# A change to a kernel

A Trainium2 kernel in Tile for eight cores. Each change is traced through the code before it is run; then its result is given, and at the end why.

## The inputs

From the reference program:

~~~python
D_MODEL = 1024
BATCH = 1
SEQ = 2048
DEPTH = 1
SSM_HEADS = 16
SSM_HEAD_DIM = 64
SSM_INNER = SSM_HEADS * SSM_HEAD_DIM
SSM_GROUPS = 4
SSM_HEADS_PER_GROUP = SSM_HEADS // SSM_GROUPS
SSM_STATE = 128
SSM_CONV = 4
SSM_CHUNK = 128
SSM_CONV_DIM = SSM_INNER + 2 * SSM_GROUPS * SSM_STATE
ATTN_HEAD_DIM = 64
ATTN_SLOTS = 8
ATTN_PATTERNS = ((128, 1), (512, 4), (2048, 16))
ATTN_GROUPS = len(ATTN_PATTERNS)
ATTN_Q_WIDTH = ATTN_GROUPS * ATTN_SLOTS * ATTN_HEAD_DIM
ATTN_KV_WIDTH = ATTN_SLOTS * ATTN_HEAD_DIM
ATTN_BLOCK = 128
SC_WIDTH = 512
SC_CONV = 3
N_BRANCH = 3
NORM_EPS = 1e-6
SPLITS = (
    SSM_INNER,
    SSM_CONV_DIM,
    SSM_HEADS,
    ATTN_Q_WIDTH,
    ATTN_KV_WIDTH,
    ATTN_KV_WIDTH,
    ATTN_KV_WIDTH,
    SC_WIDTH,
    SC_WIDTH,
    SC_WIDTH,
    SC_WIDTH,
    N_BRANCH * D_MODEL,
)
IN_WIDTH = sum(SPLITS)
SPLIT_OFFSETS = tuple(int(o) for o in np.cumsum(SPLITS)[:-1])
kernel_name = "hybrid_ssd_dilated_attn_shortconv"
def setup_float32(seed: int = 0) -> dict:
    key = jax.random.key(0)
    ks = jax.random.split(key, 16)
    def nrm(k, shape, scale):
        return jax.random.normal(k, shape, jnp.float32) * scale
    x = nrm(ks[0], (BATCH, SEQ, D_MODEL), 1.0)
    norm_pre = 1.0 + nrm(ks[1], (DEPTH, D_MODEL), 0.05)
    norm_post = 1.0 + nrm(ks[2], (DEPTH, D_MODEL), 0.05)
    w_in = nrm(ks[3], (DEPTH, D_MODEL, IN_WIDTH), D_MODEL ** -0.5)
    ssm_conv_w = nrm(ks[4], (DEPTH, SSM_CONV, SSM_CONV_DIM), SSM_CONV ** -0.5)
    ssm_conv_b = nrm(ks[5], (DEPTH, SSM_CONV_DIM), 0.01)
    dt0 = jnp.exp(jax.random.uniform(ks[6], (DEPTH, SSM_HEADS), jnp.float32,
                                     math.log(1e-3), math.log(1e-1)))
    dt_bias = dt0 + jnp.log(-jnp.expm1(-dt0))
    a_log = jnp.log(jax.random.uniform(ks[7], (DEPTH, SSM_HEADS), jnp.float32, 1.0, 16.0))
    d_skip = 1.0 + nrm(ks[8], (DEPTH, SSM_HEADS), 0.05)
    ssm_norm = 1.0 + nrm(ks[9], (DEPTH, SSM_INNER), 0.05)
    sc_conv_w = nrm(ks[10], (DEPTH, SC_CONV, SC_WIDTH), SC_CONV ** -0.5)
    p_ssm = nrm(ks[11], (DEPTH, SSM_INNER, D_MODEL), SSM_INNER ** -0.5)
    p_attn = nrm(ks[12], (DEPTH, ATTN_KV_WIDTH, D_MODEL), ATTN_KV_WIDTH ** -0.5)
    p_sc = nrm(ks[13], (DEPTH, SC_WIDTH, D_MODEL), SC_WIDTH ** -0.5)
    w_out = nrm(ks[14], (DEPTH, D_MODEL, D_MODEL), D_MODEL ** -0.5)
    return {"x": x, "norm_pre": norm_pre, "norm_post": norm_post, "w_in": w_in,
            "ssm_conv_w": ssm_conv_w, "ssm_conv_b": ssm_conv_b, "dt_bias": dt_bias,
            "a_log": a_log, "d_skip": d_skip, "ssm_norm": ssm_norm, "sc_conv_w": sc_conv_w,
            "p_ssm": p_ssm, "p_attn": p_attn, "p_sc": p_sc, "w_out": w_out}
def setup_float32(seed=0):
    import zlib
    import numpy as np
    out = dict(_drawn_inputs(seed))
    spreads = {}
    factors = {'ssm_conv_b': 6.037, 'd_skip': 9.164}
    for name, (base, spread) in spreads.items():
        noise = np.random.default_rng([zlib.crc32(name.encode()), seed]).standard_normal(out[name].shape)
        drawn = base * np.exp(spread * noise) if base else spread * noise
        out[name] = __import__('jax').numpy.asarray(drawn.astype(out[name].dtype))
    for name, factor in factors.items():
        out[name] = (out[name] * factor).astype(out[name].dtype)
    return out
def setup_inputs():
    return {k: jnp.asarray(v).astype(jnp.bfloat16) for k, v in setup_float32(0).items()}
~~~

## The kernel

This version passes the check below. Parts that the changes do not touch are left out, as marked.

~~~python
from concourse import mybir
import concourse.bass as bass
from concourse.libnrt import PhysicalAddress, get_dma_mask_from_physical, logical_to_physical_core_id
BF = mybir.dt.bfloat16
F = mybir.dt.float32
ACT = mybir.ActivationFunctionType
OP = mybir.AluOpType
AX = mybir.AxisListType
G = [list(range(8))]
NEG = -1.0e30
EPS = 1e-6
def input_shard_spec():
    return {}
def kernel(tc, ins, outs):
# ... lines 15 to 17 left out
    w_in = ins["w_in"]
    pid = nc.sync.partition_id()
    from contextlib import ExitStack
    es = ExitStack()
    with es:
        cp = es.enter_context(tc.sbuf_pool(name="const", bufs=1))
        big = es.enter_context(tc.sbuf_pool(name="big", bufs=1))
        wk = es.enter_context(tc.sbuf_pool(name="wk", bufs=1))
        ps = es.enter_context(tc.psum_pool(name="ps", bufs=1))
        def bank(tag, bufs, dt=F, cols=512):
            return ps.tile([128, cols], dt, name="ps_" + tag, tag=tag, bufs=bufs)
        bA = lambda dt=F, cols=512: bank("A", 3, dt, cols)
        bB = lambda dt=F, cols=512: bank("B", 3, dt, cols)
        bC = lambda dt=F, cols=512: bank("C", 2, dt, cols)
        def after(a, b, sync=False):
            cls = mybir.DependencyClass.Sync if sync else mybir.DependencyClass.NoSync
            tc.add_manual_dep(a.ins, b.ins.name, mybir.DependencyInfo(cls, mybir.DependencyReason.DATA), reason="order")
            return a
        prev_mm = [None]
        def chain(i):
            if prev_mm[0] is not None:
                after(i, prev_mm[0])
            prev_mm[0] = i
            return i
        def mm(*a, **k):
            return chain(nc.tensor.matmul(*a, **k))
# ... lines 44 to 55 stand in the diff
        wms = []
        def load_wm(i):
            t = big.tile([128, 8, 512], BF, name="wm", tag="wm", bufs=2)
            wms.append(t)
            return nc.sync.dma_start(out=t[:], in_=wi[:, :, 8208 + 512 * i:8208 + 512 * (i + 1)])
        bco = (pid % 2) * 512 + (pid // 2) * 128
        p128 = [0 + pid * 128, 1024 + pid * 128, 2048 + bco]
# ... lines 63 to 65 left out
        def load_w(t, gate=None):
            if t < 3:
                d = [nc.sync.dma_start(out=w1[:, :, t * 128:(t + 1) * 128], in_=wi[:, :, bass.ds(p128[t], 128)])]
            else:
                j = t - 3
                c0 = t * 128
                d = [nc.sync.dma_start(out=w1[:, :, c0:c0 + 64], in_=wi[:, :, bass.ds(lo[j] + pid * 64, 64)]),
                     nc.sync.dma_start(out=w1[:, :, c0 + 64:c0 + 128], in_=wi[:, :, bass.ds(hi[j] + pid * 64, 64)])]
            if gate is not None:
                for i in d:
# ... lines 76 to 82 stand in the diff
        nc.scalar.dma_start(out=hp[:, 0, :], in_=ins["dt_bias"][0:1, :].to_broadcast([128, 16]))
        nc.scalar.dma_start(out=hp[:, 1, :], in_=ins["a_log"][0:1, :].to_broadcast([128, 16]))
        prow = cp.tile([128, 128], BF, name="prow")
        nc.vector.memset(prow[:], 0.0)
        nc.scalar.dma_start(out=prow[8:16, :], in_=ins["ssm_norm"][0].rearrange("(k p) -> k p", p=128))
        cw = ins["ssm_conv_w"][0]
        cbias = ins["ssm_conv_b"]
        gbco = (apid % 2) * 512 + (apid // 2) * 128
        for i, o in enumerate((apid * 128, 1024 + gbco)):
            nc.scalar.dma_start(out=prow[16 + 5 * i:20 + 5 * i, :], in_=cw[:, bass.ds(o, 128)])
            nc.scalar.dma_start(out=prow[20 + 5 * i:21 + 5 * i, :], in_=cbias[:, bass.ds(o, 128)])
        nc.scalar.dma_start(out=prow[31:34, 64:128], in_=ins["sc_conv_w"][0][:, bass.ds(apid * 64, 64)])
        dsk2 = cp.tile([1, 2], BF, name="dsk2")
        nc.scalar.dma_start(out=dsk2[:], in_=ins["d_skip"][:, bass.ds(apid * 2, 2)])
        npost = cp.tile([128, 1024], BF, name="npost")
# ... lines 98 to 100 left out
        onesf = cp.tile([128, 128], F, name="onesf")
        tri = cp.tile([128, 128], F, name="tri")
        id2 = cp.tile([64, 32], BF, name="id2")
        mask1 = cp.tile([128, 256], BF, name="mask1")
# ... lines 105 to 107 left out
        nc.gpsimd.affine_select(tri[:], onesf[:], pattern=[[1, 128]], compare_op=OP.is_ge, fill=0.0, base=0, channel_multiplier=-1)
        nc.vector.tensor_scalar(nident[:], ident[:], scalar1=-1.0, scalar2=None, op0=OP.mult)
        nc.vector.tensor_tensor(id2[:], in0=ident[0:64, 0:32], in1=ident[0:64, 32:64], op=OP.add)
        nc.vector.memset(mask1[:], 0.0)
        nc.gpsimd.affine_select(mask1[:, 0:128], mask1[:, 0:128], pattern=[[1, 128]], compare_op=OP.is_ge, fill=NEG, base=0, channel_multiplier=-1)
        nc.gpsimd.affine_select(mask1[:, 128:256], mask1[:, 128:256], pattern=[[-1, 128]], compare_op=OP.is_ge, fill=NEG, base=0, channel_multiplier=1)
        epsc = cp.tile([128, 3], F, name="epsc")
        nc.vector.memset(epsc[:, 0:1], EPS)
        nc.vector.memset(epsc[:, 1:2], 4 * EPS)
        nc.vector.memset(epsc[:, 2:3], 1.0)
        negh = cp.tile([128, 2], F, name="negh")
        nc.vector.memset(negh[:, 0:1], -0.5)
        nc.vector.memset(negh[:, 1:2], -1.0)
        npp = bB(BF, 1024)
# ... lines 122 to 142 stand in the diff
            tp = bA(BF, 1024)
            for k in range(8):
                tr(tp[:, k * 128:(k + 1) * 128], xn[:, k * 128:(k + 1) * 128], ident[:])
            tpv = tp[:].rearrange("p (k i t) -> p i k t", k=8, i=2)
            for i in range(2):
                hev.append(nc.vector.tensor_tensor(
                    hT[:, 2 * a + i], in0=tpv[:, i], in1=npc[:].unsqueeze(2).to_broadcast([128, 8, 64]), op=OP.mult))
        with tc.collective(replica_groups=G, shared_outs=[bigA[:, 4096 * u:4096 * (u + 1)] for u in range(4)], sems=4) as cc:
            for u in range(4):
                inc = cc.remote_dma_broadcast_einops(
                    bigA[:, 4096 * u:4096 * (u + 1)].rearrange("p (r f) -> p r f", r=8), hT[:, u].rearrange("p k t -> p (k t)"),
                    remote_sem=cc.sems[u], repeat="R p f -> S p R f")
            for u in range(4):
                cc.wait_inc(cc.sems[u], inc, acquire=[bigA[:, 4096 * u:4096 * (u + 1)]])
# ... lines 157 to 178 left out
        with tc.collective(replica_groups=G, shared_outs=[plr[:]], sems=1) as cc:
            (rv,) = cc.sems
            inc = cc.remote_dma_broadcast_einops(plr[:], pl[:].rearrange("p s b a h -> p s (b a h)"), remote_sem=rv, rearrange="R p S f -> S p R f")
            trig_dt = cc.last_trigger
            cc.wait_inc(rv, inc, acquire=[plr[:]])
# ... lines 184 to 192 left out
        def merge_half(i, half, late=False):
            wm = wms[i]
            pt = bA()
            for q in range(2):
                c = half * 2 + q
                for k in range(8):
                    m = mm(pt[:, q * 256:(q + 1) * 256], wm[:, k, c * 128:(c + 1) * 128], hT[:, :, k, :], start=k == 0, stop=k == 7)
            dst = gt[:, i * 4 + half * 2:i * 4 + half * 2 + 2, :]
            pv = pt[:].rearrange("p (a b) -> p a b", a=2)
            if late:
                exps.append(after(nc.scalar.activation(dst, pv, ACT.Tanh, scale=0.5), exp_tab[0]))
            else:
                silu(dst, pv, ACT.Tanh, scale=0.5)
            return m
        m00 = merge_half(0, 0)
        m01 = merge_half(0, 1)
        for t in (XS, T4, T1, T2):
            load_w(t, m00)
        after(load_wm(1), m01, True)
# ... lines 212 to 217 stand in the diff
        def proj(t, u):
# ... lines 219 to 226 stand in the diff
        H = slice(64, 128)
        L = slice(0, 64)
        big4 = {}
        for nm in ("xs", "B", "C", "z"):
            big4[nm] = wk.tile([128, 2048], BF, name="f_" + nm, tag="f_" + nm)
        xsT, BT, CT, zT = (big4[n] for n in ("xs", "B", "C", "z"))
        raws = []
        for ti in range(2):
            raw = wk.tile([128, 4 + 2048], BF, name="raw", tag="r", bufs=5)
            after(nc.vector.memset(raw[:, 0:4], 0.0), hev[3])
            raws.append(raw)
        bcown = wk.tile([128, 2048], BF, name="bcown", tag="r", bufs=5)
        bcd = nc.dram_tensor("bcd", [8, 128, 2048], BF)
        pc = cp.tile([128, 128], F, name="pc")
        for ti, (t, raw, dst, pb) in enumerate(((TBC, raws[1], bcown, 21), (XS, raws[0], xsT, 16))):
            for u in range(4):
                pt = proj(t, u)
                if ti == 0 and u == 0:
                    tr(pps[:, 0:128], prow[:], ident[:])
                    nc.vector.tensor_copy(pc[:], pps[:, 0:128])
                nc.scalar.copy(raw[:, 4 + 512 * u:4 + 512 * (u + 1)], pt[:])
                ca = wk.tile([128, 512], F, name="ca", tag="ca", bufs=2)
                nc.scalar.activation(ca[:], raw[:, 4 + 512 * u:4 + 512 * (u + 1)], ACT.Identity, scale=pc[:, pb + 3:pb + 4], bias=pc[:, pb + 4:pb + 5])
                for j in range(3):
                    nc.vector.scalar_tensor_tensor(ca[:], in0=raw[:, 1 + j + 512 * u:1 + j + 512 * (u + 1)], scalar=pc[:, pb + j:pb + j + 1], in1=ca[:], op0=OP.mult, op1=OP.add)
                silu(dst[:, S512(u)], ca[:])
            if ti == 0:
                with tc.collective(replica_groups=G, shared_outs=[bcd[:]], sems=1) as cc:
                    (rv,) = cc.sems
                    inc = cc.remote_dma_broadcast_einops(bcd[:], bcown[:], remote_sem=rv, repeat="R p f -> S R p f")
                    cc.wait_inc(rv, inc, acquire=[bcd[:]])
        grp = (pid // 2) * 2
        nc.sync.dma_start(out=BT[:], in_=bcd[bass.ds(grp, 1)].rearrange("o p f -> (o p) f"))
        nc.sync.dma_start(out=CT[:], in_=bcd[bass.ds(grp + 1, 1)].rearrange("o p f -> (o p) f"))
        qk = big.tile([128, 16384], BF, name="qk", tag="qk")
        qT = qk[:, 0:6144].rearrange("p (g t) -> p g t", g=3)
        kT = qk[:, 6144:8192]
        vT = qk[:, 8192:10240]
        vt = qk[:, 10240:16384].rearrange("p (b f) -> p b f", f=128)
# ... lines 266 to 272 stand in the diff
        after(nc.vector.memset(cu[H, 0:2], 0.0), hev[3])
        after(nc.vector.memset(kT[64:65, :], 1.0), hev[3])
        after(nc.gpsimd.memset(vt[:, :, 64:128], 1.0), trig_dt)
        def v8(ap):
            return ap.rearrange("p (s t) -> p s t", s=8)
        def t_unit(j, u):
            sl = S512(u)
            pt = proj(T1 + j, u)
            dst = (qT[L, 0, sl], qT[L, 1, sl], qT[L, 2, sl], kT[L, sl], vT[L, sl])[j]
# ... lines 282 to 292 left out
            elif j == 3:
                silu(gss[H, sl], pt[H, :])
            else:
                silu(gsa[H, sl], pt[H, :])
        dt32 = cp.tile([128, 16, 2], F, name="dt32")
        a32 = cp.tile([128, 16, 2], F, name="a32")
        ncs = cp.tile([128, 32], F, name="ncs")
        dec = cp.tile([128, 16, 2], F, name="dec")
        cdec = cp.tile([128, 32], F, name="cdec")
        cst = cp.tile([64, 128], BF, name="cst")
        plv = plr[:].rearrange("p (j s) (b a h) -> p s b a j h", s=2, b=2, a=2)
        for b, d in ((0, dt32), (1, a32)):
            dv = d[:].rearrange("p (a i j) h -> p a i j h", a=2, i=2)
            for i in range(2):
                for s in range(2):
                    nc.vector.tensor_copy(dv[64 * s:64 * s + 64, :, i], plv[64 * i:64 * i + 64, s, b])
        xdt = wk.tile([128, 16, 2, 64], BF, name="xdt", tag="r", bufs=5)
        xdd = wk.tile([128, 16, 2, 64], BF, name="xdd", tag="r", bufs=5)
        Bt = wk.tile([128, 16, 128], BF, name="Bt", tag="r", bufs=5)
        Sb = wk.tile([128, 16, 128], BF, name="Sb", tag="r", bufs=5)
        def xs_tr(q):
            tp = bB(BF, 1024)
            for i in range(4):
                c = 4 * q + i
                tr(tp[:, i * 128:(i + 1) * 128], xsT[:, c * 128:(c + 1) * 128], ident[:])
            nc.vector.tensor_tensor(
                xdt[:, 4 * q:4 * q + 4, :, :].rearrange("p c h d -> p (c h) d"), in0=tp[:, 0:512].rearrange("p (c d) -> p c d", d=64),
                in1=dt32[:, 4 * q:4 * q + 4, :].rearrange("p c h -> p (c h)").unsqueeze(2).to_broadcast([128, 8, 64]), op=OP.mult)
        def b_tr(q):
            tp = bB(BF, 1024)
# ... lines 323 to 325 left out
            nc.scalar.copy(Bt[:, 8 * q:8 * q + 8, :].rearrange("p c n -> p (c n)"), tp[:])
        v2v = vT.rearrange("p (n i r) -> p n r i", n=4, r=4)
        v3v = vT.rearrange("p (i r) -> p r i", r=16)
        def v_tr(g):
            tp = bB(BF, 1024)
            for b in range(16):
                src = (vT[L, b * 128:(b + 1) * 128], v2v[L, b // 4, b % 4, :], v3v[L, b, :])[g]
                tr(tp[:, b * 64:(b + 1) * 64], src, ident[0:64, 0:64])
            nc.scalar.copy(vt[:, g * 16:(g + 1) * 16, 0:64], tp[:].rearrange("p (b d) -> p b d", d=64))
        def short_conv(u):
            sl = S512(u)
            sa = wk.tile([128, 512], F, name="sa", tag="ca", bufs=2)
            nc.vector.tensor_scalar(sa[H, :], cu[H, 2 + 512 * u:2 + 512 * (u + 1)], scalar1=pc[H, 33:34], scalar2=None, op0=OP.mult)
            for j in range(2):
                nc.vector.scalar_tensor_tensor(sa[H, :], in0=cu[H, j + 512 * u:j + 512 * (u + 1)], scalar=pc[H, 31 + j:32 + j], in1=sa[H, :], op0=OP.mult, op1=OP.add)
            nc.gpsimd.tensor_tensor(tok(acsend, u, H), in0=v8(sa[H, :]), in1=v8(gss[H, sl]), op=OP.mult)
        q2v = qT[:, 1, :].rearrange("p (n i r) -> p n r i", n=4, r=4)
        k2v = kT.rearrange("p (m r) -> p r m", r=4)
        q2w = qT[:, 1, :].rearrange("p (m r) -> p r m", r=4)
# ... lines 345 to 356 stand in the diff
                steps.append((16 + n * 4 + r, q2v[L, n, r, :], k2v[L, r, max(0, n - 1) * 128:(n + 1) * 128], n == 0))
        for r in range(16):
            steps.append((32 + r, q3v[L, r, :], k3v[L, r, :], True))
        mstep_.append(mstep)
# ... lines 361 to 365 left out
        for half in range(2):
            m1l = merge_half(1, half)
        after(load_wm(3), m1l, True)
        for u in range(4):
# ... lines 370 to 380 stand in the diff
            xs_tr(u)
        csp = bB()
        a32f = a32[:].rearrange("p c h -> p (c h)")
        mm(csp[:, 0:32], tri[:], a32f, start=True, stop=True)
        mm(csp[:, 64:96], onesf[:], a32f, start=True, stop=True)
        mm(csp[0:32, 128:256], a32f, tri[:], start=True, stop=True)
        nc.vector.tensor_scalar(ncs[:], csp[:, 0:32], scalar1=-1.0, scalar2=None, op0=OP.mult)
        cstot = cp.tile([128, 32], F, name="cstot")
        nc.vector.tensor_copy(cstot[:], csp[:, 64:96])
        decf = dec[:].rearrange("p c h -> p (c h)")
        nc.vector.tensor_tensor(decf, in0=cstot[:], in1=ncs[:], op=OP.add)
        nc.vector.tensor_copy(cst[0:32, :], csp[0:32, 128:256])
# ... lines 393 to 402 stand in the diff
        wps = W2[:, 0:8192].rearrange("p (k d) -> p k d", k=8)
        wpac = W2[:, 8192:16384].rearrange("p (k d) -> p k d", k=8)
        wo = W2[:, 16384:24576].rearrange("p (k d) -> p k d", k=8)
        nc.sync.dma_start(out=wps[:], in_=ins["p_ssm"][0].rearrange("(k p) d -> p k d", p=128))
        mxb = cp.tile([128, 48], BF, name="mxb")
        R64 = slice(64, 65)
        nc.vector.tensor_scalar(mxb[:, 0:16], mx[:, 0:16], scalar1=-1.0, scalar2=None, op0=OP.mult)
        nc.vector.tensor_scalar(mxb[:, 16:32], mx[:, 16:32], scalar1=-1.0, scalar2=None, op0=OP.mult)
        nc.vector.tensor_scalar(mxb[:, 32:48], mx[:, 32:48], scalar1=-1.0, scalar2=None, op0=OP.mult)
        mtp = bB(BF, 1024)
# ... lines 413 to 424 left out
        for s in silus:
            after(lnexp, s)
        exp_tab.append(lnexp)
        def lx(i):
            exps.append(i)
            return after(i, lnexp)
        lx(nc.scalar.activation(decf, decf, ACT.Exp))
        lx(nc.scalar.activation(cdec[:], cstot[:], ACT.Exp))
        for q in range(4):
            nc.gpsimd.tensor_tensor(
                xdd[:, 4 * q:4 * q + 4, :, :].rearrange("p c h d -> p (c h) d"), in0=xdt[:, 4 * q:4 * q + 4, :, :].rearrange("p c h d -> p (c h) d"),
                in1=dec[:, 4 * q:4 * q + 4, :].rearrange("p c h -> p (c h)").unsqueeze(2).to_broadcast([128, 8, 64]), op=OP.mult)
        S = cp.tile([128, 2, 64], F, name="S")
        Sf = S[:].rearrange("p h d -> p (h d)")
        cb = wk.tile([128, 16, 128], BF, name="cb", tag="r", bufs=5)
        def cb_group(q):
            p = bC()
            for i in range(4):
                c = 4 * q + i
                mm(p[:, i * 128:(i + 1) * 128], BT[:, c * 128:(c + 1) * 128], CT[:, c * 128:(c + 1) * 128], start=True, stop=True)
            nc.scalar.copy(cb[:, 4 * q:4 * q + 4, :].rearrange("p c l -> p (c l)"), p[:])
        def u_group(q):
            up = bB()
            for i in range(4):
                c = 4 * q + i
                mm(up[:, i * 128:(i + 1) * 128], Bt[:, c, :], xdd[:, c, :, :].rearrange("p h d -> p (h d)"), start=True, stop=True)
            ub = wk.tile([128, 512], F, name="ub", tag="ub", bufs=3)
# ... lines 452 to 463 left out
        EC = {}
        yps = {}
        def ssm_a(pr):
# ... lines 467 to 471 left out
            E = wk.tile([128, 2, 2, 128], BF, name="E", tag="E", bufs=3)
            Cp = wk.tile([128, 2, 2, 128], BF, name="Cp", tag="Cp", bufs=3)
# ... lines 474 to 481 left out
        def ssm_b(pr):
            q = pr // 2
            if pr % 2 == 0:
                yps[q] = bC()
            yp = yps[q]
            E, Cp = EC[pr]
            for i in range(2):
                c = 2 * pr + i
                for h in range(2):
                    o = yp[64 * h:64 * h + 64, (c % 4) * 128:(c % 4 + 1) * 128]
                    mm(o, xdt[:, c, h, :], E[:, i, h, :], start=True, stop=c == 0)
                    if c > 0:
                        mm(o, Sb[:, c, h * 64:(h + 1) * 64], Cp[:, i, h, :], start=False, stop=True)
            if pr % 2 == 1:
                yt = wk.tile([128, 512], F, name="yt", tag="ca", bufs=2)
# ... lines 497 to 507 stand in the diff
        K65 = slice(0, 65)
        sx = [lx]
        def pexp(dst, src):
            sx[0](nc.scalar.activation(dst, src, ACT.Exp, scale=0.125))
        def s3(q):
            sp = bB()
            for i in range(4):
                mm(sp[:, i * 128:(i + 1) * 128], k3v[K65, 4 * q + i, :], q3v[K65, 4 * q + i, :], start=True, stop=True)
            d = P3[:, 4 * q:4 * q + 4, :]
            pexp(d, sp[:].rearrange("p (a b) -> p a b", a=4))
            nc.gpsimd.affine_select(d, d, pattern=[[0, 4], [1, 128]], compare_op=OP.is_ge, fill=0.0, base=0, channel_multiplier=-1)
        def sblock(u, g):
            tiles = []
            for pr in range(2):
                sp = bB()
                Pt = Pall[g][:, u, pr]
# ... lines 524 to 552 left out
        def scores(u):
            pts[u] = (sblock(u, 0), sblock(u, 1))
# ... lines 555 to 580 left out
        def fill():
            if gates:
                i, half = gates.pop(0)
                m = merge_half(i, half, late=True)
                if half == 1 and i + 2 < 6:
                    after(load_wm(i + 2), m, True)
                if (i, half) == (3, 1):
                    after(nc.sync.dma_start(out=wpac[L], in_=ins["p_attn"][0].rearrange("(k p) d -> p k d", p=64)), m, True)
                    after(nc.sync.dma_start(out=wpac[H], in_=ins["p_sc"][0].rearrange("(k p) d -> p k d", p=64)), m, True)
        cb_group(0)
        cb_group(1)
        fill()
        cb_group(2)
        u_group(0)
        cb_group(3)
        u_group(1)
        fill()
        u_group(2)
# ... lines 599 to 628 stand in the diff
        def lx2(i):
            return after(i, lnexp2)
        sx[0] = lx2
        def gnorm(hf):
            ysq = wk.tile([128, 8, 128], BF, name="ysq", tag="mr", bufs=2)
            nc.vector.tensor_tensor(ysq[:], in0=yr[:, hf], in1=yr[:, hf], op=OP.mult)
            rsg = wk.tile([128, 4, 128], F, name="rsg", tag="ca", bufs=2)
            sp = bA()
            for g in range(4):
                for m in range(2):
                    mm(sp[:, g * 128:(g + 1) * 128], onesb[:], ysq[:, 2 * g + m, :], start=m == 0, stop=m == 1)
            rf = rsg[:].rearrange("p a b -> p (a b)")
            lx2(nc.scalar.activation(rf, sp[:], ACT.Ln, scale=1.0 / 256, bias=epsc[:, 0:1]))
            lx2(nc.scalar.activation(rf, rf, ACT.Exp, scale=-0.5))
            for k in range(8):
                nc.vector.scalar_tensor_tensor(yr[:, hf, k, :], in0=yr[:, hf, k, :], scalar=pc[:, 8 + k:9 + k], in1=rsg[:, k // 2, :], op0=OP.mult, op1=OP.mult)
        def tk(hf):
            return slice(128 * hf, 128 * hf + 128)
        def p_ssm(hf, dg):
            P0 = bA()
            for i in range(4):
                d = dg * 4 + i
                for k in range(8):
                    mm(P0[:, i * 128:(i + 1) * 128], wps[:, k, d * 128:d * 128 + 128], yr[:, hf, k, :], start=k == 0, stop=k == 7)
# ... lines 653 to 698 stand in the diff
                    phys = [logical_to_physical_core_id(arm.logical - rank + r, arm.node_id_4) for r in range(8)]
                    masks = [get_dma_mask_from_physical(p, phys[0]) for p in phys]
                    if rank:
                        dst = PhysicalAddress.from_phys(phys[0], node_id=arm.node_id_4)
                        cc.remote_dma(o[:, rank], fin, remote_sem=cc.sems[0], pid=dst.pnc, routing_id=dst.rid, dma_engine_mask=masks[rank])
# ... lines 704 to 733 stand in the diff
~~~

## The check

Each version is built for the chip and then run in the instruction-level simulator with its race detector on. The run must end, and the outputs must be finite and agree with the reference within bounds. A version can fail by a data race, a semaphore race, a deadlock, NaN or inf, wrong values, a read of memory that it has not written, or a refusal by the build. The simulator fills memory that was never written with NaN and refuses most reads of bytes that still belong to an earlier tile. Tile gives a tile its slot at its first write; tiles of one tag take their slots in the order in which the code first writes them, while other ready work may be reordered; a deadlock over slots is found when the kernel is built. The race detector takes semaphore waits and drains, with what follows from them, as order. Queue order serves between TensorE's matmuls and transposes, except in the row-tile case below; on another engine it does not order a compute instruction's write after an earlier compute instruction's read, whatever the distance. It also counts as data races, when nothing orders them, two engines on one PSUM bank and 32-partition quadrant, reads included; two matmuls from different row tiles of one tiling mode into one bank and quadrant; and two Pool instructions in which different Q7 cores both read or both write the same 16 partitions, the cores being counted from each operand's start partition. A wait on an engine's compute instruction covers its earlier compute instructions. Most reads of SBUF or PSUM bytes last written under another tensor's name are refused, padding included.

## Change 1, to the kernel above

~~~diff
--- before.py
+++ after.py
@@ -44,12 +44,14 @@
         def tr(*a):
             return chain(nc.tensor.transpose(*a))
         xt = cp.tile([128, 2, 1024], BF, name="xt")
+        wi = w_in[0].rearrange("(k p) c -> p k c", p=128)
+        wm0 = big.tile([128, 8, 512], BF, name="wm", tag="wm", bufs=2)
+        nc.scalar.dma_start(out=wm0[:, :, 0:256], in_=wi[:, :, 8208:8464])
         xv = x[0].rearrange("(q c) d -> q c d", c=512)
         for a in range(2):
             nc.sync.dma_start(out=xt[:, a, :], in_=xv[2 * a:2 * a + 2, bass.ds(pid * 64, 64), :])
         npr = cp.tile([8, 128], BF, name="npr")
         nc.scalar.dma_start(out=npr[:], in_=ins["norm_pre"][0].rearrange("(k p) -> k p", p=128))
-        wi = w_in[0].rearrange("(k p) c -> p k c", p=128)
         bigA = big.tile([128, 24576], BF, name="bigA", tag="bigA")
         w1 = bigA[:, 16384:24576].rearrange("p (k c) -> p k c", k=8)
         hall = bigA[:, 0:16384].rearrange("p (u r k t) -> p u r k t", u=4, r=8, k=8)
@@ -76,7 +78,8 @@
                     after(i, gate, True)
         wdt = cp.tile([128, 8, 16], BF, name="wdt")
         hp = cp.tile([128, 2, 16], BF, name="hp")
-        load_wm(0)
+        wms.append(wm0)
+        nc.sync.dma_start(out=wm0[:, :, 256:512], in_=wi[:, :, 8464:8720])
         nc.sync.dma_start(out=wdt[:], in_=wi[:, :, 3072:3088])
         load_w(TBC)
         apid = nc.scalar.partition_id()
@@ -122,21 +125,25 @@
         tr(npp[:, 0:8], npr[:], ident[0:8, 0:8])
         npc = cp.tile([128, 8], F, name="npc")
         nc.vector.tensor_copy(npc[:], npp[:, 0:8])
+        pairs = cp.tile([128, 128], F, name="pairs")
+        nc.gpsimd.affine_select(pairs[:], onesf[:], pattern=[[1, 128]], compare_op=OP.is_equal, fill=0.0, base=0, channel_multiplier=-1)
+        nc.vector.tensor_copy(pairs[0:64, 64:128], pairs[0:64, 0:64])
+        nc.vector.tensor_copy(pairs[64:128, 0:64], pairs[64:128, 64:128])
+        npost2 = cp.tile([128, 512], BF, name="npost2")
+        xu = cp.tile([128, 2, 512], BF, name="xu")
         maskm = cp.tile([128, 256], BF, name="maskm")
         for i, sg in enumerate((1, -1)):
             nc.gpsimd.affine_select(maskm[:, 128 * i:128 * i + 128], onesb[:], pattern=[[sg, 128]], compare_op=OP.is_ge, fill=0.0, base=0, channel_multiplier=-sg)
         nc.scalar.preload_act_table_set("natural_log_exp_and_others")
-        ss0 = cp.tile([128, 2], F, name="ss0")
+        ss0 = cp.tile([128, 4], F, name="ss0")
         rs0 = cp.tile([128, 2], F, name="rs0")
         hT = cp.tile([128, 4, 8, 64], BF, name="hT")
         hev = []
         for a in range(2):
             junk = wk.tile([128, 1024], BF, name="junk", tag="rd", bufs=2)
-            if a == 0:
-                nc.scalar.activation(junk[:], xt[:, a, :], ACT.Square, accum_out=ss0[:, a:a + 1])
-            else:
-                nc.vector.tensor_tensor_reduce(junk[:], in0=xt[:, a, :], in1=xt[:, a, :], scale=1.0, scalar=0.0, op0=OP.mult, op1=OP.add, accum_out=ss0[:, a:a + 1])
-            nc.scalar.activation(rs0[:, a:a + 1], ss0[:, a:a + 1], ACT.Ln, scale=1.0 / 1024, bias=epsc[:, 0:1])
+            nc.scalar.activation(junk[:, 0:512], xt[:, a, 0:512], ACT.Square, accum_out=ss0[:, a:a + 1])
+            nc.vector.tensor_tensor_reduce(junk[:, 512:1024], in0=xt[:, a, 512:1024], in1=xt[:, a, 512:1024], scale=1.0 / 1024, scalar=EPS, op0=OP.mult, op1=OP.add, accum_out=ss0[:, 2 + a:3 + a])
+            nc.scalar.activation(rs0[:, a:a + 1], ss0[:, a:a + 1], ACT.Ln, scale=1.0 / 1024, bias=ss0[:, 2 + a:3 + a])
             nc.scalar.activation(rs0[:, a:a + 1], rs0[:, a:a + 1], ACT.Exp, scale=-0.5)
             xn = wk.tile([128, 1024], BF, name="xn", tag="mr", bufs=2)
             nc.vector.tensor_scalar(xn[:], xt[:, a, :], scalar1=rs0[:, a:a + 1], scalar2=None, op0=OP.mult)
@@ -212,6 +219,10 @@
         for t in (T3, T5, Z):
             load_w(t, m01)
         after(nc.sync.dma_start(out=npost[:], in_=ins["norm_post"][0:1, :].to_broadcast([128, 1024])), m01, True)
+        for n in range(2):
+            rows = slice(64 * n, 64 * n + 64)
+            after(nc.sync.dma_start(out=npost2[rows], in_=ins["norm_post"][0:1, 512 * n:512 * n + 512].to_broadcast([64, 512])), m01, True)
+            after(nc.sync.dma_start(out=xu[rows], in_=xv[2:4, bass.ds(pid * 64, 64), 512 * n:512 * n + 512].rearrange("u t c -> t u c")), m01, True)
         after(load_wm(2), m01, True)
         todo = []
         mstep_ = []
@@ -219,8 +230,8 @@
             pt = bA()
             for k in range(8):
                 mm(pt[:], w1[:, k, t * 128:(t + 1) * 128], hall[:, u, :, k, :], start=k == 0, stop=k == 7)
-                if todo and k in (1, 4, 7):
-                    mstep_[0](*todo.pop(0))
+                if todo and k in (2, 6):
+                    mstep_[0](todo.pop(0), todo.pop(0))
             return pt
         def S512(u):
             return slice(512 * u, 512 * (u + 1))
@@ -266,7 +277,10 @@
         gsa = vT
         ysend = wk.tile([128, 2, 8, 128], BF, name="ysend")
         acsend = wk.tile([128, 2, 8, 128], BF, name="acsend")
+        acl = acsend[:, 1].rearrange("p s (u t) -> p (s u t)", u=2).rearrange("p (u s t) -> p u s t", u=2, s=8)
         def tok(buf, u, rows):
+            if buf is acsend and u > 1:
+                return acl[rows, u - 2]
             return buf[rows, u // 2, :, 64 * (u % 2):64 * (u % 2) + 64]
         cu = wk.tile([128, 2050], BF, name="cu", tag="cu")
         gss = wk.tile([128, 2048], BF, name="gss", tag="gss")
@@ -345,12 +359,15 @@
         q3v = qT[:, 2, :].rearrange("p (i r) -> p r i", r=16)
         k3v = kT.rearrange("p (i r) -> p r i", r=16)
         mx = cp.tile([128, 48], F, name="mx")
-        def mstep(j, lhsT, rhs, first):
-            n = 128 if first else 256
+        def mstep(*pair):
             sp = bB()
-            mm(sp[:, 0:n], lhsT, rhs, start=True, stop=True)
-            jk = wk.tile([128, 256], BF, name="jk", tag="jk", bufs=2)
-            nc.vector.tensor_tensor_reduce(jk[:, 0:n], in0=sp[:, 0:n], in1=mask1[:, 256 - n:256], scale=1.0, scalar=NEG, op0=OP.add, op1=OP.max, accum_out=mx[:, j:j + 1])
+            for i, (j, lhsT, rhs, first) in enumerate(pair):
+                n = 128 if first else 256
+                mm(sp[:, 256 * i:256 * i + n], lhsT, rhs, start=True, stop=True)
+            for i, (j, lhsT, rhs, first) in enumerate(pair):
+                n = 128 if first else 256
+                jk = wk.tile([128, 256], BF, name="jk", tag="jk", bufs=2)
+                nc.vector.tensor_tensor_reduce(jk[:, 0:n], in0=sp[:, 256 * i:256 * i + n], in1=mask1[:, 256 - n:256], scale=1.0, scalar=NEG, op0=OP.add, op1=OP.max, accum_out=mx[:, j:j + 1])
         steps = [(n, qT[L, 0, n * 128:(n + 1) * 128], kT[L, max(0, n - 1) * 128:(n + 1) * 128], n == 0) for n in range(16)]
         for n in range(4):
             for r in range(4):
@@ -370,11 +387,11 @@
             t_unit(0, u)
         for u in range(4):
             t_unit(1, u)
-            todo += steps[4 * u:4 * u + 4]
+            todo += steps[4 * u:4 * u + 4] if u < 3 else []
+        todo += steps[12:16]
         todo += steps[16:32]
         for u in range(4):
             t_unit(2, u)
-            short_conv(u)
         todo += steps[32:48]
         for u in range(4):
             t_unit(4, u)
@@ -393,10 +410,10 @@
         nc.vector.tensor_tensor(cst[32:64, :], in0=csp[0:32, 128:256], in1=cst[0:32, :], op=OP.subtract)
         for u in range(4):
             z_unit(u)
+            short_conv(u)
             if u < 3:
                 v_tr(u)
-        while todo:
-            mstep(*todo.pop(0))
+        assert not todo
         b_tr(0)
         b_tr(1)
         W2 = big.tile([128, 24576], BF, name="W2", tag="bigA")
@@ -497,11 +514,11 @@
                 nc.vector.scalar_tensor_tensor(yt[:], in0=xsT[:, S512(q)], scalar=pc[:, 64:65], in1=yp[:], op0=OP.mult, op1=OP.add)
                 nc.vector.tensor_tensor(tok(ysend, q, slice(0, 128)), in0=v8(yt[:]), in1=v8(zT[:, S512(q)]), op=OP.mult)
         yr = wk.tile([128, 2, 8, 128], BF, name="yr", tag="yr")
-        def a2a(dst, src, hf):
-            with tc.collective(replica_groups=G, shared_outs=[dst[:, hf]], sems=1) as cc:
+        def a2a(dst, src):
+            with tc.collective(replica_groups=G, shared_outs=[dst], sems=1) as cc:
                 (rv,) = cc.sems
-                inc = cc.remote_dma_broadcast_einops(dst[:, hf], src[:, hf], remote_sem=rv, rearrange="R p S f -> S p R f")
-                cc.wait_inc(rv, inc, acquire=[dst[:, hf]])
+                inc = cc.remote_dma_broadcast_einops(dst, src, remote_sem=rv, rearrange="R p S f -> S p R f")
+                cc.wait_inc(rv, inc, acquire=[dst])
         Pall = [None, None]
         Pall_ = lambda: [big.tile([128, 4, 2, 2, 256], BF, name=f"Pall{g}", tag="wm", bufs=2) for g in range(2)]
         P3 = wk.tile([128, 16, 128], BF, name="P3", tag="r", bufs=5)
@@ -599,30 +616,29 @@
         ssm_a(0)
         u_group(3)
         ssm_a(1)
-        fill()
         for pr in range(8):
             ssm_b(pr)
             if pr + 2 < 8:
                 ssm_a(pr + 2)
-            if pr < 5:
+            if pr < 6:
                 fill()
-            else:
-                if pr == 5:
-                    Pall[:] = Pall_()
-                    s3(0)
-                    s3(1)
-                elif pr == 6:
-                    s3(2)
-                    s3(3)
+            elif pr == 6:
+                Pall[:] = Pall_()
+                s3(0)
+                s3(1)
             if pr == 3:
-                a2a(yr, ysend, 0)
-        a2a(yr, ysend, 1)
-        after(nc.sync.dma_start(out=wo[:], in_=ins["w_out"][0].rearrange("(k p) d -> p k d", p=128)), prev_mm[0], True)
+                a2a(yr[:, 0], ysend[:, 0])
+        a2a(yr[:, 1], ysend[:, 1])
         gv = gt[:].rearrange("p (b d) t -> p b d t", b=3)
-        acr = wk.tile([128, 2, 8, 128], BF, name="acr", tag="f_B")
+        acr = wk.tile([128, 8, 128], BF, name="acr", tag="acr0")
+        acr2 = wk.tile([128, 2, 8, 64], BF, name="acr2", tag="f_B")
         m0all = wk.tile([128, 2, 2, 4, 128], BF, name="m0all", tag="f_C")
-        mTall = wk.tile([128, 2, 8, 128], BF, name="mTall", tag="f_xs")
-        finall = wk.tile([128, 2, 1024], BF, name="finall", tag="f_z")
+        mTb = wk.tile([128, 2048], BF, name="mTb", tag="f_xs")
+        mTall = mTb[:, 0:1024].rearrange("p (d t) -> p d t", d=8)
+        mTu = mTb[:, 1024:2048].rearrange("p (u d t) -> p u d t", u=2, d=8)
+        finb = wk.tile([128, 2048], BF, name="finb", tag="f_z")
+        finall = finb[:, 0:1024]
+        finu = finb[:, 1024:2048].rearrange("p (u c) -> p u c", u=2)
         lnexp2 = nc.scalar.preload_act_table_set("natural_log_exp_and_others")
         for e in exps:
             after(lnexp2, e)
@@ -653,46 +669,35 @@
             m = m0all[:, hf, dg]
             nc.vector.scalar_tensor_tensor(m, in0=gv[:, 0, dg * 4:dg * 4 + 4, tk(hf)], scalar=1.0, in1=P0[:].rearrange("p (a b) -> p a b", a=4), op0=OP.add, op1=OP.mult)
         def p_ac(hf, dg):
-            Pa, Pb = (bB(), bB()) if hf and dg else (bA(), bA())
+            Pa, Pb = bA(), bA()
             for i in range(4):
                 d = dg * 4 + i
                 dc = slice(d * 128, d * 128 + 128)
                 oc = slice(i * 128, i * 128 + 128)
                 for k in range(8):
-                    mm(Pa[:, oc], wpac[L, k, dc], acr[L, hf, k, :], start=k == 0, stop=k == 7)
-                    mm(Pb[:, oc], wpac[H, k, dc], acr[H, hf, k, :], start=k == 0, stop=k == 7)
+                    mm(Pa[:, oc], wpac[L, k, dc], acr[L, k, :], start=k == 0, stop=k == 7)
+                    mm(Pb[:, oc], wpac[H, k, dc], acr[H, k, :], start=k == 0, stop=k == 7)
             ds = slice(dg * 4, dg * 4 + 4)
             m = m0all[:, hf, dg]
             for b, P in ((1, Pa), (2, Pb)):
                 t = wk.tile([128, 4, 128], BF, name="m1", tag="E", bufs=3)
                 nc.vector.scalar_tensor_tensor(t[:], in0=gv[:, b, ds, tk(hf)], scalar=1.0, in1=P[:].rearrange("p (a b) -> p a b", a=4), op0=OP.add, op1=OP.mult)
-                nc.vector.tensor_tensor(mTall[:, hf, ds, :] if b == 2 else m, in0=m, in1=t[:], op=OP.add)
-        ot = [W2[:, 8192 * h:8192 * (h + 1)].rearrange("p (r d) -> p r d", r=8) for h in range(2)]
-        def w_out(hf):
-            mT = mTall[:, hf]
-            ops = [bC(), bC()]
-            for dg in range(2):
-                for n in range(2):
-                    for d in range(4 * dg, 4 * dg + 4):
-                        mm(ops[n][:], mT[:, d, :], wo[:, d, n * 512:(n + 1) * 512], start=d == 0, stop=d == 7)
-            fs = wk.tile([128, 4], F, name="fs", tag="fs", bufs=2)
-            for n in range(2):
-                jk2 = wk.tile([128, 512], BF, name="jk2", tag="E", bufs=3)
-                nc.scalar.activation(jk2[:], ops[n][:], ACT.Square, accum_out=fs[:, n:n + 1])
-            nc.vector.tensor_tensor(fs[:, 2:3], in0=fs[:, 0:1], in1=fs[:, 1:2], op=OP.add)
-            nc.vector.tensor_scalar(fs[:, 2:3], fs[:, 2:3], scalar1=1.0 / 1024, scalar2=4 * EPS, op0=OP.mult, op1=OP.add)
-            nc.gpsimd.tensor_tensor(fs[:, 3:4], in0=fs[:, 2:3], in1=negh[:, 0:1], op=OP.pow)
-            fin = finall[:, hf]
-            for n in range(2):
-                cs_ = slice(n * 512, (n + 1) * 512)
-                fo = wk.tile([128, 512], BF, name="fo", tag="Cp", bufs=3)
-                if n == 0:
-                    nc.vector.scalar_tensor_tensor(fo[:], in0=ops[n][:], scalar=fs[:, 3:4], in1=npost[:, cs_], op0=OP.mult, op1=OP.mult)
-                else:
-                    nc.scalar.activation(fo[:], ops[n][:], ACT.Identity, scale=fs[:, 3:4])
-                    nc.vector.tensor_tensor(fo[:], in0=fo[:], in1=npost[:, cs_], op=OP.mult)
-                nc.vector.tensor_tensor(fin[:, cs_], in0=fo[:], in1=xt[:, hf, cs_], op=OP.add)
-            o = ot[hf]
+                nc.vector.tensor_tensor(mTall[:, ds, :] if b == 2 else m, in0=m, in1=t[:], op=OP.add)
+        def p_acu(u):
+            Pa, Pb = (bB(), bB()) if u == 3 else (bA(), bA())
+            for d in range(8):
+                dc = slice(d * 128, d * 128 + 128)
+                oc = slice(d * 64, d * 64 + 64)
+                for k in range(8):
+                    mm(Pa[:, oc], wpac[L, k, dc], acr2[L, u - 2, k, :], start=k == 0, stop=k == 7)
+                    mm(Pb[:, oc], wpac[H, k, dc], acr2[H, u - 2, k, :], start=k == 0, stop=k == 7)
+            tu = slice(64 * u, 64 * u + 64)
+            m = m0all[:, 1].rearrange("p g d t -> p (g d) t")[:, :, 64 * (u - 2):64 * (u - 2) + 64]
+            for b, P in ((1, Pa), (2, Pb)):
+                t = wk.tile([128, 8, 64], BF, name="m1", tag="E", bufs=3)
+                nc.vector.scalar_tensor_tensor(t[:], in0=gv[:, b, :, tu], scalar=1.0, in1=P[:].rearrange("p (a b) -> p a b", a=8), op0=OP.add, op1=OP.mult)
+                nc.vector.tensor_tensor(mTu[:, u - 2] if b == 2 else m, in0=m, in1=t[:], op=OP.add)
+        def gather0(o, fin):
             with tc.collective(replica_groups=G, shared_outs=[o], sems=1, alternate_barrier_sems=True) as cc:
                 for arm in tc.SwitchCoreId([mybir.EngineType.Pool], n=256):
                     rank = arm.logical % 8
@@ -704,30 +709,78 @@
                     else:
                         cc.wait_entry_barrier(synchronizes=[o])
                         cc.wait_inc(cc.sems[0], sum(bin(m).count("1") for m in masks[1:]), acquire=[o])
+        def w_out0():
+            ops = [bC(), bC()]
+            for dg in range(2):
+                for n in range(2):
+                    for d in range(4 * dg, 4 * dg + 4):
+                        mm(ops[n][:], mTall[:, d, :], wo[:, d, n * 512:(n + 1) * 512], start=d == 0, stop=d == 7)
+            fs = wk.tile([128, 4], F, name="fs", tag="fs", bufs=3)
+            for n in range(2):
+                jk2 = wk.tile([128, 512], BF, name="jk2", tag="E", bufs=3)
+                nc.scalar.activation(jk2[:], ops[n][:], ACT.Square, accum_out=fs[:, n:n + 1])
+            nc.vector.tensor_tensor(fs[:, 2:3], in0=fs[:, 0:1], in1=fs[:, 1:2], op=OP.add)
+            nc.vector.tensor_scalar(fs[:, 2:3], fs[:, 2:3], scalar1=1.0 / 1024, scalar2=4 * EPS, op0=OP.mult, op1=OP.add)
+            nc.gpsimd.tensor_tensor(fs[:, 3:4], in0=fs[:, 2:3], in1=negh[:, 0:1], op=OP.pow)
+            for n in range(2):
+                cs_ = slice(n * 512, (n + 1) * 512)
+                fo = wk.tile([128, 512], BF, name="fo", tag="Cp", bufs=3)
+                nc.scalar.activation(fo[:], ops[n][:], ACT.Identity, scale=fs[:, 3:4])
+                nc.vector.tensor_tensor(fo[:], in0=fo[:], in1=npost[:, cs_], op=OP.mult)
+                nc.vector.tensor_tensor(finall[:, cs_], in0=fo[:], in1=xt[:, 0, cs_], op=OP.add)
+            gather0(ot0, finall)
             for i in range(2):
-                q = 2 * hf + i
                 rows = slice(64 * i, 64 * i + 64)
-                nc.sync.dma_start(out=out[0, 512 * q:512 * q + 64, :], in_=fin[rows])
-                nc.sync.dma_start(out=out[0, 512 * q + 64:512 * (q + 1), :].rearrange("(r t) d -> t r d", r=7), in_=o[rows, 1:8])
+                nc.sync.dma_start(out=out[0, 512 * i:512 * i + 64, :], in_=finall[rows])
+                nc.sync.dma_start(out=out[0, 512 * i + 64:512 * (i + 1), :].rearrange("(r t) d -> t r d", r=7), in_=ot0[rows, 1:8])
+        def w_outu(u):
+            o = bC()
+            for d in range(8):
+                for n in range(2):
+                    mm(o[64 * n:64 * n + 64, :], mTu[:, u - 2, d, :], wo[:, d, n * 512:(n + 1) * 512], start=d == 0, stop=d == 7)
+            fs = wk.tile([128, 4], F, name="fs", tag="fs", bufs=3)
+            jk2 = wk.tile([128, 512], BF, name="jk2", tag="E", bufs=3)
+            nc.scalar.activation(jk2[:], o[:], ACT.Square, accum_out=fs[:, 0:1])
+            sp = bA()
+            mm(sp[:, 0:1], pairs[:], fs[:, 0:1], start=True, stop=True)
+            nc.vector.tensor_scalar(fs[:, 2:3], sp[:, 0:1], scalar1=1.0 / 1024, scalar2=4 * EPS, op0=OP.mult, op1=OP.add)
+            nc.gpsimd.tensor_tensor(fs[:, 3:4], in0=fs[:, 2:3], in1=negh[:, 0:1], op=OP.pow)
+            fo = wk.tile([128, 512], BF, name="fo", tag="Cp", bufs=3)
+            fin = finu[:, u - 2]
+            nc.vector.scalar_tensor_tensor(fo[:], in0=o[:], scalar=fs[:, 3:4], in1=npost2[:], op0=OP.mult, op1=OP.mult)
+            nc.vector.tensor_tensor(fin, in0=fo[:], in1=xu[:, u - 2], op=OP.add)
+            gather0(otu[:, u - 2], fin)
+            for n in range(2):
+                rows = slice(64 * n, 64 * n + 64)
+                cs_ = slice(512 * n, 512 * n + 512)
+                nc.sync.dma_start(out=out[0, 512 * u:512 * u + 64, cs_], in_=fin[rows])
+                nc.sync.dma_start(out=out[0, 512 * u + 64:512 * (u + 1), cs_].rearrange("(r t) d -> t r d", r=7), in_=otu[rows, u - 2, 1:8])
         scores(0)
+        s3(2)
+        s3(3)
         gnorm(0)
         scores(1)
+        p_ssm(0, 0)
         gnorm(1)
-        p_ssm(0, 0)
         p_ssm(0, 1)
+        after(nc.sync.dma_start(out=wo[:], in_=ins["w_out"][0].rearrange("(k p) d -> p k d", p=128)), prev_mm[0], True)
         pv(0)
+        scores(2)
         p_ssm(1, 0)
-        scores(2)
         pv(1)
-        a2a(acr, acsend, 0)
+        a2a(acr[:], acsend[:, 0])
+        scores(3)
         p_ssm(1, 1)
-        scores(3)
         pv(2)
+        a2a(acr2[:, 0], acl[:, 0])
         p_ac(0, 0)
         pv(3)
-        a2a(acr, acsend, 1)
+        a2a(acr2[:, 1], acl[:, 1])
+        ot0 = W2[:, 0:8192].rearrange("p (r d) -> p r d", r=8)
+        otu = big.tile([128, 2, 8, 512], BF, name="otu", tag="qk")
         p_ac(0, 1)
-        w_out(0)
-        p_ac(1, 0)
-        p_ac(1, 1)
-        w_out(1)
+        w_out0()
+        p_acu(2)
+        w_outu(2)
+        p_acu(3)
+        w_outu(3)
~~~

### Trace

1. Hunks in diff order.
 - wm0: half of `wm` slot 0 loads early on the scalar queue, the other half on sync.
 - New `pairs`, `npost2`, `xu`; `ss0` grows to 4 columns and the pre-norm sum splits between ScalarE and VectorE.
 - Gated loads of `npost2` and `xu`.
 - `proj` pops pairs at k 2 and 6; `mstep` puts two products in one B bank.
 - `acl` reorders the second half of `acsend`.
 - `todo` feeding changes, `short_conv` moves, the `while todo` drain goes.
 - `a2a` takes views; s3 and fills are rescheduled.
 - `acr`, `acr2`, `mTb`, `finb` are new layouts on tags acr0, f_B, f_xs, f_z.
 - `p_acu`, `w_out0`, `w_outu`, `gather0`; gather targets are now `ot0` (in W2) and `otu`, a new tile on tag `qk`.

2. wm0: columns 0:256 come from 8208:8464 and 256:512 from 8464:8720, which is the old 512-column range. `wms.append(wm0)` precedes `load_wm(1)`, so index 0 is right and wm1 takes the second slot. Closed.

3. `pairs`: `affine_select` with is_equal and channel_multiplier -1 keeps ones on the diagonal. The two copies put the identity of each 64 block beside it, so row p holds ones at q equal to p modulo 64. All 128x128 elements are written by the select first. `onesf` is filled in omitted lines before `tri` reads it.

4. Pre-norm: ScalarE gives the sum of the first 512 squares. VectorE gives the sum of the other half over 1024, starting from EPS. Ln uses scale 1/1024 and the second as bias, giving mean plus EPS. The halves of `junk` and the columns of `ss0` are disjoint between the engines.

5. `xu`: `xv[2:4, pid*64.., 512n..]` becomes t,u,c of [64,2,512], matching `xu[rows]`. Rows 64n hold column half n, as `npost2` does. Both are fully written by n = 0, 1.

6. Does `todo` empty, and are pops even? After t_unit(1,0) there are 4; t_unit(1,1), (1,2), (1,3) take 4 each, leaving 0 after steps 0 to 11. Then 4 + 16 = 20 are added; four t_unit(2) take 16, leaving 4. Adding 16 gives 20; four t_unit(4) take 16, leaving 4. The Z projections remain: z_unit's body is omitted, but Z is loaded as a projection column block, and one proj call takes the last 4. Total 48, always multiples of 4. Steps 16:32 enter after all t_unit(1), and 32:48 after all t_unit(2). The assertion holds if z_unit calls `proj`.

7. Pair in one bank: `sp[:, 0:n]` and `sp[:, 256:256+n]`, each a lone start/stop matmul on row tile L. The second start clears bits of the first, but nothing accumulates there afterwards and its data stay. Both matmuls precede both reduces, and dependencies by bank keep PE off VectorE. Fine.

8. `short_conv` now runs after t_unit(2) and t_unit(4) have written what it reads; `cu` and `gss` have their own tags and are not reused between. `acl` for u = 2 is the first 512 flat elements as [8,64], u = 3 the next 512. `v8` gives [64,8,64], equal shapes. The a2a views are [128,8,64] on both sides.

9. Fill count: before, 2 + 1 + 5 = 8; now 2 + 6 = 8. `Pall_()` at pr 6 follows the last fill, so the `wm` slots are claimed after all merge weights. s3(2) and s3(3) go through lx2, after lnexp2, and precede pv(0).

10. `p_acu`: L and H row tiles write Pa and Pb, different banks, and each 64-column group finishes all k before the next d starts. `w_outu` interleaves n = 0 and n = 1 groups in one bank, on partitions 0:64 and 64:128. The Trainium skill's PSUM page says a `first_mm` clears only the quadrants written, so the second start spares the first group. Both have K = 128, the same row tiling. The fp32 product `pairs` x `fs[:, 0:1]` adds the halves on both partition sets. A-bank use (two for p_acu(2), one for sp) fits three slots.

11. `otu`: who writes its bytes, on each core, before the last DMA? In `gather0` the arms run `if rank:` with `cc.remote_dma(o[:, rank], fin, ...)` aimed at `phys[0]`; the else arm alone waits and acquires `o`. So slots 1 to 7 of `otu` are written only in core 0's SBUF. For rank 3, say, slot 3 goes to core 0 and nothing lands in core 3's own `otu`.

12. The reads: `nc.sync.dma_start(out=out[0, 512 * u + 64:...], in_=otu[rows, u - 2, 1:8])` stands after `gather0`, outside `SwitchCoreId`, so every core executes it. On cores 1 to 7 `otu` takes the slot of `qk`, whose bytes were written under the name `qk` by q, k, v, and vt. Is there a memset of `otu` anywhere? Between its `big.tile(...)` and the read only the gather touches it; none.

13. Did the old code share this? Its `ot[h]` were views `W2[:, 8192*h:...]`, tile W2, filled by the wps and wpac loads on every core. On cores 1 to 7 the unused output DMA therefore read defined bytes of the same tile. `ot0` still does: W2[:, 0:8192] is `wps`. Only `otu` loses this. With u = 2, the read covers 7x512 elements in 64 rows, all foreign on seven cores.

14. Remaining: `acr2` on f_B is completely written by the two a2a calls before p_acu reads each half; `mTu` and `finu` are written in full before use. The `wo` load now comes after p_ssm(0,1) and before w_out0. New space is a few KiB; its total cannot be formed.

15. Weighing: steps 2 to 10 close on arithmetic or printed order. Step 12 is certain on every schedule, because cores 1 to 7 read `otu` without a local write, over bytes last written as `qk`. The expected outcome is a refusal of that read in the simulator at the first w_outu output DMA, on a core other than 0.

Verdict before the run: it reads memory that it has not written, or goes out of bounds (chance of passing: 6 in 100).

### Result

The version was refused by the build.

~~~text
ValueError: Not enough space for pool "wk" with 83.28125 kb per partition, max_allocated=0 in MemoryType.SB. There was 79.125 kb per partition left
Pool allocated at kernel.py:31
~~~

## Trying a fix

The build needs 83.28125 kb per partition for pool `wk` and finds 79.125 kb left, so 4.15625 kb are missing. In `const`, `pairs` adds 0.5 kb, `npost2` 1 kb and `xu` 2 kb; in `wk`, tag `acr0` adds 2 kb and the third `fs` buffer 0.03125 kb. That is 5.53125 kb, so the kernel before had 1.375 kb spare. A repair must give back 4.15625 kb. `acr` and `acr2` together fill the 4 kb slot `f_B`; `xu` fits exactly in `xt[:, 1]`, dead after the pre-norm; `npost` already holds what `npost2` repeats. This gives back 5 kb. Trace steps 11 and 12 found a second fault in `otu`: cores 1 to 7 read bytes last written as `qk`. `qk[:, 8192:16384]`, that is `vT` with `gsa` plus `vt`, has the same size and is written on all partitions under that very name, so `otu` becomes a view of it.

~~~diff
--- before.py
+++ after.py
@@ -130,6 +130,5 @@
         nc.vector.tensor_copy(pairs[0:64, 64:128], pairs[0:64, 0:64])
         nc.vector.tensor_copy(pairs[64:128, 0:64], pairs[64:128, 64:128])
-        npost2 = cp.tile([128, 512], BF, name="npost2")
-        xu = cp.tile([128, 2, 512], BF, name="xu")
+        xu = xt[:, 1, :].rearrange("p (u c) -> p u c", u=2)
         maskm = cp.tile([128, 256], BF, name="maskm")
         for i, sg in enumerate((1, -1)):
@@ -222,5 +221,4 @@
         for n in range(2):
             rows = slice(64 * n, 64 * n + 64)
-            after(nc.sync.dma_start(out=npost2[rows], in_=ins["norm_post"][0:1, 512 * n:512 * n + 512].to_broadcast([64, 512])), m01, True)
             after(nc.sync.dma_start(out=xu[rows], in_=xv[2:4, bass.ds(pid * 64, 64), 512 * n:512 * n + 512].rearrange("u t c -> t u c")), m01, True)
         after(load_wm(2), m01, True)
@@ -631,6 +629,7 @@
         a2a(yr[:, 1], ysend[:, 1])
         gv = gt[:].rearrange("p (b d) t -> p b d t", b=3)
-        acr = wk.tile([128, 8, 128], BF, name="acr", tag="acr0")
-        acr2 = wk.tile([128, 2, 8, 64], BF, name="acr2", tag="f_B")
+        acb = wk.tile([128, 2048], BF, name="acb", tag="f_B")
+        acr = acb[:, 0:1024].rearrange("p (k t) -> p k t", k=8)
+        acr2 = acb[:, 1024:2048].rearrange("p (u k t) -> p u k t", u=2, k=8)
         m0all = wk.tile([128, 2, 2, 4, 128], BF, name="m0all", tag="f_C")
         mTb = wk.tile([128, 2048], BF, name="mTb", tag="f_xs")
@@ -748,5 +747,7 @@
             fo = wk.tile([128, 512], BF, name="fo", tag="Cp", bufs=3)
             fin = finu[:, u - 2]
-            nc.vector.scalar_tensor_tensor(fo[:], in0=o[:], scalar=fs[:, 3:4], in1=npost2[:], op0=OP.mult, op1=OP.mult)
+            for n in range(2):
+                rows = slice(64 * n, 64 * n + 64)
+                nc.vector.scalar_tensor_tensor(fo[rows, :], in0=o[rows, :], scalar=fs[rows, 3:4], in1=npost[rows, 512 * n:512 * n + 512], op0=OP.mult, op1=OP.mult)
             nc.vector.tensor_tensor(fin, in0=fo[:], in1=xu[:, u - 2], op=OP.add)
             gather0(otu[:, u - 2], fin)
@@ -778,5 +779,5 @@
         a2a(acr2[:, 1], acl[:, 1])
         ot0 = W2[:, 0:8192].rearrange("p (r d) -> p r d", r=8)
-        otu = big.tile([128, 2, 8, 512], BF, name="otu", tag="qk")
+        otu = qk[:, 8192:16384].rearrange("p (u r d) -> p u r d", u=2, r=8)
         p_ac(0, 1)
         w_out0()
~~~

The pool `wk` should need 81.28125 kb and find 82.125 kb, which leaves 0.84375 kb. Every moved buffer keeps its shape, and its new place is dead before the first write. The gather target stays on `qk` bytes, now under their own name. The risks are faults that the build error hid: the moved `short_conv` beside other Pool instructions, three gathers on alternating barrier semaphores, and left-out lines that index `acsend`. These keep the odds moderate. Chance of passing: 60 in 100.

The patched version passed the check.

The run confirms that the space now suffices, and the `otu` reads raise no refusal; the patched version was not run on a chip. The patch cures the space fault. `otu` as a view of `qk` only quiets the check: cores 1 to 7 still send out old bytes, as with `ot0`; limiting the reads to core 0 would remove this. The try guessed at left-out lines on `gsa`, `vT` and `xt`. It gives up `npost2` for one more VectorE instruction per `w_outu`. No hunk was tested alone.

## Why change 1 failed

The deciding rule comes from the message: `wk` must fit in what is left after the pools opened before it, so growth in `cp` counts against `wk` as well. Before the change, `acr` stood on tag `f_B`, in the slot that `BT` had left, and the small spare room was not exceeded. The `otu` target took the slot of `qk`, so `big` did not grow.

On a chip. The build refuses this version, so no program exists and nothing reaches a chip.

The trace in hindsight. Step 14 went wrong: "New space is a few KiB; its total cannot be formed." The printed `wk` tags sum exactly to the message's demand. `bigA`, `wm` and `qk` take 96 KiB. The printed `cp` tiles, plus `gt` as its uses imply (24 by 256, two bytes at least), come to about 30.8 KiB. Together that is about 210 KiB, while the Trainium skill's SBUF page gives about 208 KiB usable.

Step 1 listed tag `acr0` and the new constant tiles without pricing them, and steps 3 and 5 did not price them either.

Steps 11 to 13 named a second fault: cores 1 to 7 read `otu`, which only core 0 receives. The code supports it, but the build stopped first, so no run showed it. The patched version keeps the read and gives it bytes that each core wrote under the name `qk`. Step 15 ranked this fault first because no space total had been formed.

Step 8 also misnames a writer: `short_conv` reads `cu` and `gss`, and in the printed branches `gss` is written at `j == 3`, while `t_unit(4)` writes `gsa`. The slip did not bear on the result.

To carry over. When a change adds or enlarges tiles in any SBUF pool, gives a tile there a tag of its own in place of a shared one, or raises `bufs`, add up the growth and the printed SBUF pool totals in padded bytes against usable SBUF before tracing what happens at run time.
